# A change to a kernel

A Trainium2 kernel in raw Bass. Each change is traced through the code before it is run; then its result is given, and at the end why.

## The inputs

From the reference program:

~~~python
D_MODEL = 1024
BATCH = 1
SEQ = 512
DEPTH = 1
MEM_LEN = 256
CONV_WIDTH = 512
CONV_K = 3
HG_HEADS = 4
HG_F = 128
HG_I = 128
HG_QK = HG_HEADS * HG_F
HG_WIDTH = HG_HEADS * HG_I
HG_CHUNK = 32
MEM_HEADS = 4
MEM_HEAD_DIM = 128
MEM_WIDTH = MEM_HEADS * MEM_HEAD_DIM
N_BRANCH = 3
BRANCH_WIDTH = 512
D_FF = 4 * D_MODEL
ALPHA = (2.0 * DEPTH) ** 0.25
BETA = (8.0 * DEPTH) ** -0.25
LN_EPS = 1e-5
RMS_EPS = 1e-6
IN_SPLITS = (CONV_WIDTH, CONV_WIDTH, CONV_WIDTH, HG_QK, HG_QK, HG_WIDTH, HG_WIDTH, MEM_WIDTH, D_MODEL, D_MODEL, D_MODEL)
IN_COLS = sum(IN_SPLITS)
kernel_name = "hybrid_conv_hgrn2_memattn_postnorm"
_drawn_inputs = setup_inputs
def setup_inputs(seed: int = 0) -> dict:
    key = jax.random.key(seed)
    ks = jax.random.split(key, 20)
    nrm = jax.random.normal
    f32 = jnp.float32
    return {
        'x': nrm(ks[0], (BATCH, SEQ, D_MODEL), f32),
        'mem': nrm(ks[1], (BATCH, MEM_LEN, D_MODEL), f32),
        'lower_bounds': 0.02 * nrm(ks[2], (DEPTH, HG_QK), f32),
        'w_in': nrm(ks[3], (DEPTH, D_MODEL, IN_COLS), f32) * D_MODEL ** -0.5,
        'conv_w': nrm(ks[4], (DEPTH, CONV_K, CONV_WIDTH), f32) * CONV_K ** -0.5,
        'hg_norm_w': 1.0 + 0.02 * nrm(ks[5], (DEPTH, HG_I), f32),
        'w_mem_k': nrm(ks[6], (DEPTH, D_MODEL, MEM_WIDTH), f32) * D_MODEL ** -0.5,
        'w_mem_v': nrm(ks[7], (DEPTH, D_MODEL, MEM_WIDTH), f32) * (D_MODEL ** -0.5 * BETA),
        'w_branch': nrm(ks[8], (DEPTH, N_BRANCH, BRANCH_WIDTH, D_MODEL), f32) * (BRANCH_WIDTH ** -0.5 * BETA),
        'b_gate': 0.02 * nrm(ks[9], (DEPTH, N_BRANCH * D_MODEL), f32),
        'w_o': nrm(ks[10], (DEPTH, D_MODEL, D_MODEL), f32) * (D_MODEL ** -0.5 * BETA),
        'ln1_g': 1.0 + 0.02 * nrm(ks[11], (DEPTH, D_MODEL), f32),
        'ln1_b': 0.02 * nrm(ks[12], (DEPTH, D_MODEL), f32),
        'w_up': nrm(ks[13], (DEPTH, D_MODEL, D_FF), f32) * (D_MODEL ** -0.5 * BETA),
        'w_down': nrm(ks[14], (DEPTH, D_FF, D_MODEL), f32) * (D_FF ** -0.5 * BETA),
        'ln2_g': 1.0 + 0.02 * nrm(ks[15], (DEPTH, D_MODEL), f32),
        'ln2_b': 0.02 * nrm(ks[16], (DEPTH, D_MODEL), f32),
    }
def setup_inputs(seed=0):
    import zlib
    import numpy as np
    out = dict(_drawn_inputs(seed))
    spreads = {}
    factors = {'mem': 6.068,
     'hg_norm_w': 64.0,
     'w_mem_k': 6.932,
     'w_mem_v': 5.81,
     'b_gate': 8.0,
     'ln1_g': 7.595,
     'ln1_b': 7.854,
     'ln2_g': 8.165,
     'ln2_b': 8.173}
    for name, (base, spread) in spreads.items():
        noise = np.random.default_rng([zlib.crc32(name.encode()), seed]).standard_normal(out[name].shape)
        drawn = base * np.exp(spread * noise) if base else spread * noise
        out[name] = __import__('jax').numpy.asarray(drawn.astype(out[name].dtype))
    for name, factor in factors.items():
        out[name] = (out[name] * factor).astype(out[name].dtype)
    return out
~~~

## The kernel

This version passes the check below. Parts that the changes do not touch are left out, as marked.

~~~python
from contextlib import ExitStack
import concourse.bass as bass
from concourse import mybir
F32 = mybir.dt.float32
F32R = mybir.dt.float32r
U32 = mybir.dt.uint32
ALU = mybir.AluOpType
ACT = mybir.ActivationFunctionType
AX_X = mybir.AxisListType.X
P = 128
T = 512
D = 1024
KD = D // P
M = 256
WID = 512
HEADS = WID // P
TB = T // P
C = 32
NCH = T // C
QD = P // C
DFF = 4 * D
DEPTH = 1
ALPHA = (2.0 * DEPTH) ** 0.25
LN_EPS = 1e-5
RMS_EPS = 1e-6
SCALE = float(P) ** -0.5
SLAB = 2048
MAIN = 4
COL = dict(cb=0, cc=WID, ch=2 * WID, q=3 * WID, f=4 * WID, v=5 * WID, g=6 * WID, mq=7 * WID, gate=8 * WID)
PROJ = ["mq", "f", "q", "v", "g", "cc", "ch", "cb"]
S_PROJ, N_PROJ = 4, len(PROJ)
S_GATE, N_GATE = S_PROJ + 2 * N_PROJ, 6
S_OUT = S_GATE + 3 * N_GATE
S_MLP, N_MLP = S_OUT + 4, 11
G_MLP = DFF // D
M_PROJ, M_GATE = 8, 8 + 2 * 16
M_OUT = M_GATE + 3 * 16
M_MLP = M_OUT + 8
AUX_PRO = [("t%d" % i, 4 + i % 4) for i in range(13)]
AUX_HALF = ([("as%d" % b, 4 + b) for b in range(4)] + [("pt%d" % b, 4 + b) for b in range(4)]
            + [("pv0", 4), ("pv1", 5), ("sc0", 4), ("sc1", 5), ("ko0", 6), ("ko1", 7), ("kv0", 6), ("kv1", 7)]
            + [("out0", 4), ("out1", 5), ("ms0", 6), ("ms1", 7)])
AUX_LN = [("x%d%d" % (b, j), 4 + 2 * (b % 2) + j) for b in range(TB) for j in range(2)]
PRODUCTS = ("m1", "m5", "m6", "m3", "m2", "m7", "m4")
FORM_OF = dict(m1=0, m2=1, m5=2, m7=3, m6=4, m3=5, m4=0)
FORMS = 6
UP_SLABS = 4
PAIRS = 4
DOWN_BANK = dict(m1=4, m6=4, m7=4, m4=4, m5=6, m3=6, m2=0)
DOWN_OPENS = ("m1", "m5", "m2")
LAST_READ = dict(m6="m1", m7="m6", m4="m7", m3="m5")
SHARED = ((2, 0), (2, 1), (3, 0), (0, 0))
LAST_BLOCKS = (2, 3, 0)
LAST_FOUR = (("m7", 0), ("m4", 0), ("m7", 1), ("m4", 1))
def made(g, name, r):
    at = 2 * PRODUCTS.index(name) + r
    if g == G_MLP - 1 and (name, r) in LAST_FOUR:
        at = 2 * len(PRODUCTS) - 4 + LAST_FOUR.index((name, r))
    return 2 * len(PRODUCTS) * g + at + 1
def down_bank(g, name):
    return 2 if g == G_MLP - 1 and name == "m4" else DOWN_BANK[name]
def down_slab(g, name):
    return S_MLP + g * N_MLP + UP_SLABS + PRODUCTS.index(name)
def uses(bank, seq):
    return sum(1 for _, b in seq if b == bank)
class Aux:
    def __init__(self, seq, before):
        self.seq = seq
        self.index = {n: i for i, (n, _) in enumerate(seq)}
        self.bank = dict(seq)
        self.first = sum(len(s) * r for s, r in before)
        self.before = {b: sum(uses(b, s) * r for s, r in before) for b in range(4, 8)}
    def done(self, name, it=0):
        return it * len(self.seq) + (self.first + self.index[name] + 1)
    def earlier(self, name, it=0):
        b = self.bank[name]
        return it * uses(b, self.seq) + (self.before[b] + uses(b, self.seq[:self.index[name]]))
    def read(self, name, it=0):
        return self.earlier(name, it) + 1
PRO = Aux(AUX_PRO, [])
HALF = Aux(AUX_HALF, [(AUX_PRO, 1)])
LNT = Aux(AUX_LN, [(AUX_PRO, 1), (AUX_HALF, 2)])
def build(nc, x, mem, lower_bounds, w_in, conv_w, hg_norm_w, w_mem_k, w_mem_v, w_branch, b_gate, w_o,
          ln1_g, ln1_b, w_up, w_down, ln2_g, ln2_b, out):
    ds = bass.ds
    with ExitStack() as ctx:
        def sb(name, shape, dt=F32):
            return ctx.enter_context(nc.sbuf_tensor(name, shape, dt))
        def sem(name):
            return ctx.enter_context(nc.semaphore(name))
        raw = sb("raw", [P, 2, SLAB])
        w_hi = sb("w_hi", [P, 4, SLAB], F32R)
        w_lo = sb("w_lo", [P, 4, SLAB], F32R)
        x_hi = sb("x_hi", [P, KD, T], F32R)
        x_lo = sb("x_lo", [P, KD, T], F32R)
        y_hi = sb("y_hi", [P, 3 * HEADS, T], F32R)
# ... lines 97 to 102 left out
        PT_ROW = (6, 7, 10, 11)
# ... lines 104 to 110 left out
        def heads2(n):
            return two[:, n, :].rearrange("p (h t) -> p h t", h=2)
# ... lines 113 to 119 left out
        def chunks(buf):
            return buf.rearrange("p h (n c) -> p (h n) c", c=C)
# ... lines 122 to 131 left out
        sc_causal = small[:, 6144:7168].rearrange("p (h b t) -> p h b t", h=2, b=TB)
        mem_k = small[:, 7168:8192].rearrange("p (h m) -> p h m", h=HEADS)
        mem_v = small[:, 8192:9216].rearrange("p (b w) -> p b w", b=2)
        causal_f = small[:, 0:P]
        ones_f = small[:, P:2 * P]
        raw_v = small[:, 256:256 + 2 * SLAB].rearrange("p (e n) -> p e n", e=2)
        merged = small[:, 0:4096].rearrange("p (k t) -> p k t", k=KD)
        ln_par = small[:, 4096:8192].rearrange("p (n d) -> p n d", n=4)
        raw_a = small[:, 0:SLAB]
        raw_b = small[:, SLAB:2 * SLAB]
        raw_c = small[:, 2 * SLAB:3 * SLAB]
        h_kept = small[:, 8192:9216].rearrange("p (j t) -> p j t", j=PAIRS)
        form_hi, form_lo = (y.rearrange("p (f a) t -> p f (a t)", f=FORMS) for y in (y_hi, y_lo))
        ident = sb("ident", [P, P])
        ones = sb("ones", [P, P], F32R)
        scan_keep = sb("scan_keep", [P, T], mybir.dt.uint8)
        causal = sb("causal", [P, P], U32)
        par = sb("par", [P, 41])
        CONV_W, LB, NORM_W = 24, 36, 40
        lbw = sb("lbw", [P, 6, HEADS])
        eps = sb("eps", [P, 2])
        smx = sb("smx", [P, 4, TB, 2])
        decay = sb("decay", [P, 2 * TB, QD])
        decays = sb("decays", [P, 2 * TB, QD + 1])
        stats = sb("stats", [P, 2, 6])
# ... lines 157 to 159 left out
        bank = [ctx.enter_context(nc.psum_tensor("bank%d" % n, [P, T], F32))[:, :] for n in range(8)]
# ... lines 161 to 165 left out
        slab_landed = [sem("slab_landed0"), sem("slab_landed1")]
# ... lines 167 to 169 left out
        slab_hi = sem("slab_hi")
        slab_lo = sem("slab_lo")
# ... lines 172 to 186 left out
        c_landed, sums_made = sem("c_landed"), sem("sums_made")
        up_done, up_read = sem("up_done"), sem("up_read")
        h_squared, form_step, forms_made = sem("h_squared"), sem("form_step"), sem("forms_made")
        forms_hi, forms_ready = sem("forms_hi"), sem("forms_ready")
        kept_hi, kept_ready = sem("kept_hi"), sem("kept_ready")
        down_done, down_read = sem("down_done"), sem("down_read")
# ... lines 193 to 195 left out
        OPERANDS = 10
        def proj_round(half):
            return half * 4 + 2
        def gate_round(i):
            return i * 4 + 10
        OUT_ROUND = 22
        def mlp_round(g):
            return g * 4 + 24
        def main_of(eng, rnd, t):
            eng.wait_ge(tile_done, rnd * MAIN + (t + 1))
            return bank[t % MAIN]
        def main_copied(eng, rnd, t):
            eng.wait_ge(main_read[t % MAIN], rnd + (t // MAIN + 1))
        def aux_of(eng, phase, name, it=0):
            eng.wait_ge(aux_done, phase.done(name, it))
            return bank[phase.bank[name]]
        def aux_copied(eng, phase, name, it=0):
            eng.wait_ge(aux_read[phase.bank[name]], phase.read(name, it))
        block = ctx.enter_context(nc.Block())
        def rows(w):
            return w.rearrange("(k p) c -> p k c", p=P)
        win, wup, wout = rows(w_in[0]), rows(w_up[0]), rows(w_o[0])
        wdn = w_down[0].rearrange("(k two p) c -> p two k c", two=2, p=P)
        def down_block(g, k, n):
            return wdn[:, k - 1, g * PAIRS:(g + 1) * PAIRS, (n - 1) * WID:n * WID]
        def as_block(buf):
            return buf.rearrange("p (k c) -> p k c", k=PAIRS)
# ... lines 223 to 227 left out
        def direct_slab(g, d):
            return S_MLP + g * N_MLP + d if d < UP_SLABS else down_slab(g, "m2")
        @block.sync
        def _(sp):
            def load(s, r, src, k):
                if not isinstance(s, int) or s >= 2:
                    sp.wait_ge(slab_lo, s - 1)
                if len(src.shape) == 4:
                    src = src.rearrange("p k n c -> p k (n c)")
                sp.dma_start(raw[:, r, :].rearrange("p (k c) -> p k c", k=k), src).then_inc(slab_landed[r], 16)
            for j in range(4):
                part = slice(j * 256, (j + 1) * 256)
# ... lines 240 to 248 left out
            def x_load(e):
                part = slice(e * WID, (e + 1) * WID)
                sp.dma_start(x_tok[:, :, part], x_t[:, :, part]).then_inc(x_landed[e], 16)
# ... lines 252 to 255 left out
            for to, rows_of in ((par_rows[0:24], b_gate[0].rearrange("(r p) -> r p", p=P)),
                                (par_rows[24:36], conv_w[0].rearrange("t (r p) -> (t r) p", p=P)),
                                (par_rows[36:40], lower_bounds[0].rearrange("(r p) -> r p", p=P)),
                                (par_rows[40:41], hg_norm_w)):
                sp.dma_start(to, rows_of).then_inc(small_landed, 16)
            with sp.Fori(0, 2) as half:
                for j, name in enumerate(PROJ):
# ... lines 263 to 275 left out
            for e in range(2):
                for h in range(2):
                    load(S_OUT + 2 * e + h, h, wout[:, 4 * h:4 * h + 4, e * WID:(e + 1) * WID], 4)
            def direct(g, d, src, k):
                n = S_MLP + 5 * g + d
                if n < S_MLP + 2:
                    sp.wait_ge(slab_lo, n - 1)
                else:
                    before = 5 * g + d - 2
                    sp.wait_ge(slab_lo, direct_slab(before // 5, before % 5) + 1)
                sp.dma_start(raw[:, n % 2, :].rearrange("p (k c) -> p k c", k=k), src).then_inc(slab_landed[n % 2], 16)
            def up_load(g, j):
                direct(g, j, wup[:, :, g * D + j * 256:g * D + (j + 1) * 256], KD)
            for g in range(G_MLP):
                up_load(g, 0)
                up_load(g, 1)
                if g == 0:
                    sp.wait_ge(merged_split, KD)
                else:
                    sp.wait_ge(slab_lo, down_slab(g - 1, "m4") + 1)
                sp.dma_start(as_block(raw_a), down_block(g, 1, 1)).then_inc(a_landed, 16)
                if g:
                    sp.wait_ge(slab_lo, down_slab(g - 1, "m7") + 1)
                sp.dma_start(as_block(raw_b), down_block(g, 2, 2)).then_inc(b_landed, 16)
                if g == 0:
                    sp.wait_ge(x1_ready, 2 * TB)
                else:
                    sp.wait_ge(sums_made, 4 * g)
                sp.dma_start(as_block(raw_c), down_block(g, 1, 2)).then_inc(c_landed, 16)
                up_load(g, 2)
                up_load(g, 3)
                direct(g, 4, down_block(g, 2, 1), PAIRS)
            def store(b, e):
                part = slice(e * WID, (e + 1) * WID)
                sp.dma_start(out_t[b][:, part], resid[:, b, part]).then_inc(stored, 16)
            for n, (b, e) in enumerate(SHARED):
                if n == 2:
                    sp.wait_ge(y_ready, 1)
                    store(3, 1)
                if n == 3:
# ... lines 316 to 324 left out
        def _(pool):
            chain = [0]
            def after(ins):
                ins.then_inc(pool_chain, 1)
                chain[0] += 1
                pool.wait_ge(pool_chain, chain[0])
# ... lines 331 to 345 left out
            for half in range(2):
                def parts(src, high, low, n, ready):
                    pool.tensor_copy(high, src).then_inc(half_hi, 1)
                    pool.wait_ge(half_hi, n)
                    pool.tensor_tensor(low, src, high.bitcast(F32), ALU.subtract).then_inc(ready, 1)
                if half == 0:
                    for t in range(4):
# ... lines 353 to 377 left out
        def _(act):
            def hi(s, slot, tiles=None):
                r = slot_raw[0]
                if tiles is not None:
                    act.wait_ge(tile_done, tiles)
                act.wait_ge(slab_landed[r], s * 8 - (16 + 8 * r))
                act.activation(w_hi[:, slot, :], raw[:, r, :], ACT.Copy).then_inc(slab_hi, 1)
                slot_raw[0] = 1 - r
            slot_raw = [0]
            def part_hi(slot, part, landed, ready):
                act.wait_ge(landed, 16)
                act.activation(w_hi[:, slot, part], raw[:, slot, part], ACT.Copy).then_inc(ready, 1)
            for j in range(4):
                src = aux_of(act, PRO, "t%d" % j).rearrange("p (k m) -> p k m", k=2)
                act.activation(memt_hi[:, 2 * j:2 * j + 2, :], src, ACT.Copy).then_inc(transposed_hi, 1)
                part_hi(0, slice(j * WID, (j + 1) * WID), front_landed[j], front_hi if j < 3 else slab_hi)
            part_hi(1, slice(0, SLAB // 2), front_landed[4], front_hi)
            part_hi(1, slice(SLAB // 2, SLAB), front_landed[5], slab_hi)
            def value_hi(e):
                act.wait_ge(value_landed[e], 16)
                act.activation(w_hi[:, 2 + e, :], raw_v[:, e], ACT.Copy).then_inc(slab_hi, 1)
            def x_parts(ks):
                for k in ks:
                    act.activation(x_hi[:, k, :], aux_of(act, PRO, "t%d" % (4 + k)), ACT.Copy)\
                        .then_inc(transposed_hi, 1)
# ... lines 403 to 417 left out
            with act.Fori(0, 2) as half:
                s0 = half * N_PROJ + S_PROJ
                rnd = proj_round(half)
                def hi_next(r):
                    hi(s0 + (r + 2), (r + 2) % 4, rnd * MAIN + (2 * r - 2))
# ... lines 423 to 452 left out
                for b in range(TB):
                    act.activation(y_hi[:, PT_ROW[b], :], aux_of(act, HALF, "pt%d" % b, half), ACT.Copy).then_inc(pt_rounded, 1)
                hi_next(3)
                for j in range(2):
                    t = main_of(act, rnd, 6 + j).rearrange("p (b h v) -> p b h v", b=2, h=2)
                    act.activation(v_tok[:, 2 * j:2 * j + 2], t, ACT.Copy).then_inc(main_read[2 + j], 1)
                aux_of(act, HALF, "pv1", half)
                for h in range(2):
                    act.activation(y_hi[:, ds(half * 2 + (8 + h), 1), :], bank[4 + h],
                                   ACT.Copy).then_inc(attn_hi, 1)
                hi_next(4)
                act.wait_ge(operands, half * OPERANDS + 7)
# ... lines 465 to 467 left out
                for h in range(2):
                    act.activation(conv_u[:, h, :], main_of(act, rnd, 10 + h), ACT.Copy)\
                        .then_inc(main_read[2 + h], 1)
                    if h == 0:
                        for g in range(2):
                            t = aux_of(act, HALF, "ko%d" % g, half).rearrange("p (b f) -> p b f", b=TB)
                            act.activation(kout_t[:, g], t, ACT.Copy).then_inc(aux_read[6 + g], 1)
                hi_next(6)
                hi_next(7)
# ... lines 477 to 491 left out
                for h in range(2):
                    act.wait_ge(hgrn_ready, half * 2 + (h + 1))
                    act.activation(y_hi[:, ds(half * 2 + (4 + h), 1), :], o_norm[:, h, :], ACT.Copy)\
                        .then_inc(hgrn_hi, 1)
            def gates(i, last):
                rnd = gate_round(i)
                s0 = i * N_GATE + S_GATE
                free = {0: 0, 1: 2, 2: 4, 3: 8, 4: 10, 5: 12}
                def hi_gate(r):
                    hi(s0 + (r + 2), (r + 2) % 3, rnd * MAIN + free[r])
# ... lines 502 to 512 left out
            def merged_parts(h):
                for k in range(4 * h, 4 * h + 4):
                    act.wait_ge(merge_done, 1 + 2 * KD + k + 1)
                    act.activation(y_hi[:, k, :], merged[:, k, :], ACT.Copy).then_inc(merged_hi, 1)
            with act.Fori(0, 2) as i:
                gates(i, False)
# ... lines 519 to 522 left out
            def norm(n):
                act.wait_ge(var_ready, n + 1)
                act.activation(lnw[:, 0:1], mv[:, 1:2], ACT.Sqrt, bias=eps[:, 0:1]).then_inc(std_ready, 1)
            def x1_parts(b):
                for j in range(2):
                    t = aux_of(act, LNT, "x%d%d" % (b, j)).rearrange("p (k t) -> p k t", k=4)
                    act.activation(x_hi[:, 4 * j:4 * j + 4, b * P:(b + 1) * P], t, ACT.Copy).then_inc(x1_hi, 1)
            norm(0)
            norm(1)
# ... lines 532 to 538 left out
            x1_parts(3)
            def split(s, src):
                act.activation(w_hi[:, (s - S_MLP) % 4, :], src, ACT.Copy).then_inc(slab_hi, 1)
            def direct_hi(g, d):
                n = S_MLP + 5 * g + d
                act.wait_ge(slab_landed[n % 2], 16 * (n // 2 - 1))
                split(direct_slab(g, d), raw[:, n % 2, :])
            def up_hi(g, j):
                if g == 0:
                    act.wait_ge(tile_done, mlp_round(0) * MAIN)
                else:
                    act.wait_ge(down_done, made(g - 1, PRODUCTS[3 + j], 1))
                direct_hi(g, j)
            def down_hi(g, name):
                p = PRODUCTS.index(name)
                if p < UP_SLABS:
                    act.wait_ge(up_done, 8 * g + 2 * p + 2)
                else:
                    act.wait_ge(down_done, made(g, PRODUCTS[p - 4], 1))
                if name == "m2":
                    direct_hi(g, 4)
                    return
                if name == "m1":
                    act.wait_ge(a_landed, 16 * (g + 1))
                elif name == "m3":
                    act.wait_ge(b_landed, 16 * (g + 1))
                else:
                    act.wait_ge(sums_made, 4 * g + ("m5", "m6", "m4", "m7").index(name) + 1)
                split(down_slab(g, name), raw_b if name in ("m3", "m7") else raw_a)
            def even_tile(g, j):
                n = 8 * g + 2 * j
                act.wait_ge(up_done, n + 1)
                if n:
                    act.wait_ge(forms_ready, n // 2)
                act.activation(h_forms[:, 0:2, :], bank[(2 * j) % MAIN].rearrange("p (a t) -> p a t", a=2), ACT.Relu)\
                    .then_inc(up_read, 1)
                act.wait_ge(up_read, n + 1)
                act.activation(h_forms[:, 0:2, :], h_forms[:, 0:2, :], ACT.Square).then_inc(h_squared, 1)
            def odd_tile(g, j):
                n = 8 * g + 2 * j + 1
                act.wait_ge(up_done, n + 1)
                act.activation(h_forms[:, 3:5, :], bank[(2 * j + 1) % MAIN].rearrange("p (a t) -> p a t", a=2), ACT.Relu)\
                    .then_inc(up_read, 1)
                act.wait_ge(up_read, n + 1)
                act.activation(h_forms[:, 2, :], h_forms[:, 4, :], ACT.Square)
                act.activation(h_kept[:, j, :], h_forms[:, 3, :], ACT.Square).then_inc(h_squared, 1)
            def forms_to_hi(g, j):
                act.wait_ge(forms_made, 4 * g + j + 1)
                act.activation(form_hi[:, :, j * 256:(j + 1) * 256], h_forms[:, 1:7, :], ACT.Copy).then_inc(forms_hi, 1)
            def mlp(g):
                if g == 0:
                    up_hi(0, 2)
                up_hi(g, 3)
                for j in range(PAIRS):
                    even_tile(g, j)
                    odd_tile(g, j)
                    down_hi(g, PRODUCTS[j])
                    forms_to_hi(g, j)
                down_hi(g, "m2")
                act.activation(form_hi[:, FORM_OF["m4"], :], h_kept.rearrange("p j t -> p (j t)"), ACT.Copy)\
                    .then_inc(kept_hi, 1)
                down_hi(g, "m7")
                down_hi(g, "m4")
                if g < G_MLP - 1:
                    for j in range(3):
                        up_hi(g + 1, j)
                else:
                    for n, b in enumerate(LAST_BLOCKS):
                        act.wait_ge(var_two, n + 1)
                        act.activation(last_norm[:, n, 1:2], last_norm[:, n, 1:2], ACT.Sqrt, bias=eps[:, 0:1])\
                            .then_inc(std_two, 1)
                        act.activation(last_norm[:, n, 3:4], last_norm[:, n, 0:1], ACT.Copy, scale=-1.0)\
# ... lines 611 to 626 left out
        def _(dve):
            raw_slot = [0]
            def lo(s, slot):
                r = raw_slot[0]
                dve.wait_ge(slab_hi, s + 1)
                dve.tensor_tensor(w_lo[:, slot, :], raw[:, r, :], w_hi[:, slot, :].bitcast(F32), ALU.subtract)\
                    .then_inc(slab_lo, 1)
                raw_slot[0] = 1 - r
            def low_of(dst, src, high):
                return dve.tensor_tensor(dst, src, high.bitcast(F32), ALU.subtract)
            def part_lo(slot, part, high, n, ready):
                dve.wait_ge(high, n)
                low_of(w_lo[:, slot, part], raw[:, slot, part], w_hi[:, slot, part]).then_inc(ready, 1)
            for j in range(4):
                dve.wait_ge(transposed_hi, j + 1)
# ... lines 642 to 651 left out
            def value_lo(e):
                dve.wait_ge(slab_hi, 2 + e + 1)
                low_of(w_lo[:, 2 + e, :], raw_v[:, e], w_hi[:, 2 + e, :]).then_inc(slab_lo, 1)
            def x_parts(ks):
                for k in ks:
                    n = "t%d" % (4 + k)
                    dve.wait_ge(transposed_hi, 4 + k + 1)
                    low_of(x_lo[:, k, :], bank[PRO.bank[n]], x_hi[:, k, :]).then_inc(aux_read[PRO.bank[n]], 1)
            value_lo(0)
            x_parts(range(0, 4))
# ... lines 662 to 679 left out
            CHAIN_HALF = 15
            STATES_HALF = 4
            with dve.Fori(0, 2) as half:
# ... lines 683 to 685 left out
                def link(ins):
                    ins.then_inc(dve_chain, 1)
                    chain[0] += 1
                    return chain[0]
                def linked(n):
                    dve.wait_ge(dve_chain, half * CHAIN_HALF + (3 + n))
                def omlb(h):
                    return lbw[:, 5, ds(half * 2 + h, 1)]
                lo(s0 + 2, 2)
                for h in range(2):
                    dve.wait_ge(qm_rounded, half * 2 + (h + 1))
                    low_of(qm_lo[:, h, :], bank[h], qm_hi[:, h, :]).then_inc(main_read[h], 1)
                lo(s0 + 3, 3)
                for b in range(TB):
# ... lines 700 to 751 left out
                def over(q, width):
                    return decay[:, :, q:q + 1].to_broadcast((P, 2 * TB, width))
# ... lines 754 to 807 left out
                    def tap(n, h=h):
                        return par[:, ds(half * 2 + (CONV_W + 4 * n + h), 1)]
# ... lines 810 to 836 left out
                for h in range(2):
                    r = ds(half * 2 + (4 + h), 1)
                    dve.wait_ge(hgrn_hi, half * 2 + (h + 1))
                    low_of(y_lo[:, r, :], o_norm[:, h:h + 1, :], y_hi[:, r, :]).then_inc(branch_split, 1)
                assert chain[0] == CHAIN_HALF, chain
            def gates(i, last):
                rnd = gate_round(i)
                s0 = i * N_GATE + S_GATE
# ... lines 845 to 860 left out
            def merged_parts(h):
                for k in range(4 * h, 4 * h + 4):
                    dve.wait_ge(merged_hi, k + 1)
                    low_of(y_lo[:, k, :], merged[:, k, :], y_hi[:, k, :]).then_inc(merged_split, 1)
            with dve.Fori(0, 2) as i:
                gates(i, False)
# ... lines 867 to 871 left out
            def ln_link(ins):
                ins.then_inc(ln_step, 1)
                ln_chain[0] += 1
                dve.wait_ge(ln_step, ln_chain[0])
            def half_of(b, e):
                return resid[:, b, e * WID:(e + 1) * WID]
# ... lines 878 to 891 left out
            def stats_of(rnd, t, b, e):
                main_copied(dve, rnd, t)
                st = dve.bn_stats(stats[:, e, :], half_of(b, e))
                if e == 1:
                    ln_link(st)
            def x1_parts(b):
                for j in range(2):
                    dve.wait_ge(x1_hi, 2 * b + j + 1)
                    n = "x%d%d" % (b, j)
                    part = (slice(None), slice(4 * j, 4 * j + 4), slice(b * P, (b + 1) * P))
                    low_of(x_lo[part], bank[LNT.bank[n]].rearrange("p (k t) -> p k t", k=4), x_hi[part])\
                        .then_inc(aux_read[LNT.bank[n]], 1)
            dve.wait_ge(x_again, 16)
            dve.wait_ge(ln_landed, 64)
            def mixed(b, e):
                w = 2 * b + e
                z = resid[:, b, e * WID:(e + 1) * WID]
                dve.scalar_tensor_tensor(z, z, ALPHA, main_of(dve, OUT_ROUND, w), ALU.mult, ALU.add)\
                    .then_inc(main_read[w % MAIN], 1)
# ... lines 911 to 921 left out
            x1_parts(TB - 1)
            steps = [0]
            def step(ins):
                ins.then_inc(form_step, 1)
                steps[0] += 1
                dve.wait_ge(form_step, steps[0])
            def mlp_lo(s, src):
                dve.wait_ge(slab_hi, s + 1)
                low_of(w_lo[:, (s - S_MLP) % 4, :], src, w_hi[:, (s - S_MLP) % 4, :]).then_inc(slab_lo, 1)
            def up_lo(g, j):
                mlp_lo(S_MLP + g * N_MLP + j, raw[:, (S_MLP + 5 * g + j) % 2, :])
            def down_lo(g, name):
                src = raw[:, (S_MLP + 5 * g + 4) % 2, :] if name == "m2" else raw_b if name in ("m3", "m7") else raw_a
                mlp_lo(down_slab(g, name), src)
            def sum_of(g, name):
                to = raw_b if name == "m7" else raw_a
                if name in ("m5", "m7"):
                    dve.wait_ge(c_landed, 16 * (g + 1))
                    other = raw_c
                elif name == "m6":
                    dve.wait_ge(b_landed, 16 * (g + 1))
                    other = raw_b
                else:
                    n = S_MLP + 5 * g + 4
                    dve.wait_ge(slab_landed[n % 2], 16 * (n // 2 - 1))
                    other = raw[:, n % 2, :]
                dve.tensor_tensor(to, to, other, ALU.add).then_inc(sums_made, 1)
            def forms(g, j):
                dve.wait_ge(h_squared, 8 * g + 2 * j + 2)
                a21, a11, a12, m5, m7, m6, m3 = (h_forms[:, n, :] for n in range(7))
                dve.tensor_tensor(m7, a11, a21, ALU.subtract)
                step(dve.tensor_tensor(m5, a21, h_kept[:, j, :], ALU.subtract))
                step(dve.tensor_tensor(m6, m5, a11, ALU.subtract))
                dve.tensor_tensor(m3, m6, a12, ALU.add).then_inc(forms_made, 1)
            def forms_lo(g, j):
                dve.wait_ge(forms_hi, 4 * g + j + 1)
                part = slice(j * 256, (j + 1) * 256)
                low_of(form_lo[:, :, part], h_forms[:, 1:7, :], form_hi[:, :, part]).then_inc(forms_ready, 1)
            def half_two(b, e):
                buf = smx if b < 2 else decay
                at = buf[:].rearrange("p a b c -> p (a b c)") if b < 2 else buf[:].rearrange("p a b -> p (a b)")
                return at[:, 12 * (b % 2) + 6 * e:12 * (b % 2) + 6 * e + 6]
            def both_two(b):
                buf = smx if b < 2 else decay
                at = buf[:].rearrange("p a b c -> p (a b c)") if b < 2 else buf[:].rearrange("p a b -> p (a b)")
                return at[:, 12 * (b % 2):12 * (b % 2) + 12]
            def down_add(g, name, r):
                b = r if name in ("m5", "m7", "m4") else 2 + r
                e = 0 if name in ("m1", "m2", "m4") else 1
                op = ALU.subtract if name in ("m6", "m7") else ALU.add
                dve.wait_ge(resid_ready, b + 1)
                dve.wait_ge(down_done, made(g, name, r))
                if made(g, name, r) > 1:
                    dve.wait_ge(down_read, made(g, name, r) - 1)
                if g == G_MLP - 1 and name == "m7":
                    z = half_of(b, 0)
                    dve.tensor_tensor(z, z, bank[DOWN_BANK[name] + r], ALU.add)
                z = half_of(b, e)
                dve.tensor_tensor(z, z, bank[down_bank(g, name) + r], op).then_inc(down_read, 1)
            def half_stats(g, name, r):
                b = r if name in ("m5", "m7", "m4") else 2 + r
                e = 0 if name in ("m1", "m2", "m4") else 1
                dve.wait_ge(down_read, made(g, name, r))
                ln_link(dve.bn_stats(half_two(b, e), half_of(b, e)))
            def moments(n, b):
                dve.bn_aggr(last_norm[:, n, 0:2], both_two(b)).then_inc(var_two, 1)
            def scales(n):
                dve.wait_ge(std_two, n + 1)
                dve.reciprocal(last_norm[:, n, 2:3], last_norm[:, n, 1:2]).then_inc(scales_ready, 1)
            def own_begin(n, b, e):
                z = half_of(b, e)
                dve.wait_ge(var_two, n + 1)
                dve.scalar_tensor_tensor(z, z, last_norm[:, n, 0:1], ln_par[:, 2, e * WID:(e + 1) * WID],
                                         ALU.subtract, ALU.mult)
            def own_end(n, b, e):
                z = half_of(b, e)
                dve.wait_ge(scales_ready, n + 1)
                dve.scalar_tensor_tensor(z, z, last_norm[:, n, 2:3], ln_par[:, 3, e * WID:(e + 1) * WID],
                                         ALU.mult, ALU.add).then_inc(y_ready, 1)
            def norm_two(n, b):
                dve.bn_aggr(mv[:], both_two(b)).then_inc(var_ready, 1)
                dve.wait_ge(var_ready, TB + n + 1)
                for e in range(2):
                    dve.scalar_tensor_tensor(half_of(b, e), half_of(b, e), mv[:, 0:1],
                                             ln_par[:, 2, e * WID:(e + 1) * WID], ALU.subtract, ALU.mult)
                dve.wait_ge(std_ready, TB + n + 1)
                ln_link(dve.reciprocal(lnw[:, 1:2], lnw[:, 0:1]))
                for e in range(2):
                    dve.scalar_tensor_tensor(half_of(b, e), half_of(b, e), lnw[:, 1:2],
                                             ln_par[:, 3, e * WID:(e + 1) * WID], ALU.mult, ALU.add)\
                        .then_inc(y_ready, 1)
            def mlp(g, last):
                if g == 0:
                    up_lo(0, 2)
                up_lo(g, 3)
                for j in range(PAIRS):
                    forms(g, j)
                    down_lo(g, PRODUCTS[j])
                    forms_lo(g, j)
                    sum_of(g, ("m5", "m6", "m4", "m7")[j])
                for name in ("m1", "m5"):
                    for r in range(2):
                        down_add(g, name, r)
                down_lo(g, "m2")
                dve.wait_ge(kept_hi, g + 1)
                low_of(form_lo[:, FORM_OF["m4"], :], h_kept.rearrange("p j t -> p (j t)"), form_hi[:, FORM_OF["m4"], :])\
                    .then_inc(kept_ready, 1)
                down_add(g, "m6", 0)
                down_lo(g, "m7")
                down_add(g, "m6", 1)
                down_add(g, "m3", 0)
                if last:
                    half_stats(g, "m3", 0)
                down_lo(g, "m4")
                down_add(g, "m3", 1)
                if last:
# ... lines 1038 to 1077 left out
        def _(pe):
            def begin(rnd, t):
                r = rnd + t // MAIN
                if not isinstance(r, int) or r > 0:
                    pe.wait_ge(main_read[t % MAIN], r)
                return bank[t % MAIN]
            def begin_aux(phase, name, it=0):
                n = phase.earlier(name, it)
                if not isinstance(n, int) or n > 0:
                    pe.wait_ge(aux_read[phase.bank[name]], n)
                return bank[phase.bank[name]]
            def slab(s):
                pe.wait_ge(slab_lo, s + 1)
            def three(dst, a, b, first, last, goes_on=False):
                pe.matmul(dst, a[0], b[0], start=first, stop=False, skip_group_check=goes_on)
                pe.matmul(dst, a[0], b[1], start=False, stop=False, skip_group_check=goes_on)
                return pe.matmul(dst, a[1], b[0], start=False, stop=last, skip_group_check=goes_on)
            def w_part(slot, at, n):
                return w_hi[:, slot, at:at + n], w_lo[:, slot, at:at + n]
            def both(hi_, lo_, *at):
                return hi_[at], lo_[at]
            ALL = slice(None)
            def mem_transposed(j):
                pe.wait_ge(mem_landed[j], 16)
                t = begin_aux(PRO, "t%d" % j)
                for k in range(2):
                    for b in range(2):
                        c = (2 * j + k) * P
                        tr = pe.transpose(t[:, (2 * k + b) * P:(2 * k + b + 1) * P], mem_tok[:, b, c:c + P],
                                          ident[:])
                tr.then_inc(aux_done, 1)
            def x_transposed(ks):
                for k in ks:
                    t = begin_aux(PRO, "t%d" % (4 + k))
                    for b in range(TB):
                        tr = pe.transpose(t[:, b * P:(b + 1) * P], x_tok[:, b, k * P:(k + 1) * P], ident[:])
                    tr.then_inc(aux_done, 1)
            def keep_busy(n):
                for _ in range(n):
                    pe.transpose(bank[3][:, 0:P], ident[:], ident[:])
# ... lines 1118 to 1163 left out
            def feature_part(dst, tokens, slot, c):
                for k in range(KD):
                    mm = three(dst[:, tokens], w_part(slot, k * 256 + c * P, P), both(x_hi, x_lo, ALL, k, tokens),
                               k == 0, k == KD - 1)
                return mm
            def feature_tile(rnd, t, slot, c, among=None):
                dst = begin(rnd, t)
                for k in range(KD):
                    mm = three(dst, w_part(slot, k * 256 + c * P, P), both(x_hi, x_lo, ALL, k),
                               k == 0, k == KD - 1)
                    if k == KD - 1:
                        mm.then_inc(tile_done, 1)
                    if among is not None:
                        among(k)
# ... lines 1178 to 1182 left out
                def blk(b):
                    return slice(b * P, (b + 1) * P)
                def slab_tiles(j):
                    slab(s0 + j)
                    for c in range(2):
                        feature_tile(rnd, 2 * j + c, j % 4, c)
# ... lines 1189 to 1241 left out
                def scores_among(h):
                    def step(k):
                        if k != 4:
                            return
                        if h == 0:
                            pe.wait_ge(operands, half * OPERANDS + 8)
                        begin_aux(HALF, "sc%d" % h, half)
                        scores(h).then_inc(aux_done, 1)
                    return step
                def keys_among(k):
                    if k == 4:
                        pe.wait_ge(operands, half * OPERANDS + 9)
                        for h in range(2):
                            t = begin_aux(HALF, "ko%d" % h, half)
                            for b in range(TB):
                                tr = pe.transpose(t[:, blk(b)], lf[:, h, blk(b)], ident[:])
                            tr.then_inc(aux_done, 1)
                def updates_among(k):
                    if k == 3:
                        for h in range(2):
                            main_copied(pe, rnd, 6 + h)
                        for h in range(2):
                            t = begin_aux(HALF, "kv%d" % h, half)
                            for b in range(TB - 1):
                                mm = pe.matmul(t[:, blk(b)], kout_t[:, h, b, :], v_tok[:, b, h, :], start=True,
                                               stop=True)
                            mm.then_inc(aux_done, 1)
# ... lines 1269 to 1317 left out
            def token_chunk(dst, b, e, k, slots):
                return three(dst, both(y_hi, y_lo, ALL, k, slice(b * P, (b + 1) * P)),
                             w_part(slots[e][k // 4], (k % 4) * WID, WID), k == 0, k == KD - 1)
            def token_tiles(rnd, t0, slots, first):
                for b in range(TB):
                    for e in range(2):
                        dst = begin(rnd, t0 + 2 * b + e)
                        for k in range(KD):
                            if b == 0:
                                first(e, k)
                            mm = token_chunk(dst, b, e, k, slots)
                        mm.then_inc(tile_done, 1)
            def x1_transposed(b):
                pe.wait_ge(x1_ready, 2 * (b + 1))
                for j in range(2):
                    t = begin_aux(LNT, "x%d%d" % (b, j))
                    for k in range(4):
                        c = (4 * j + k) * P
                        tr = pe.transpose(t[:, k * P:(k + 1) * P], resid[:, b, c:c + P], ident[:])
                    tr.then_inc(aux_done, 1)
# ... lines 1338 to 1370 left out
            for u in range(4):
                feature_part(bank[u], slice(T // 2, T), u // 2, u % 2).then_inc(up_done, 1)
            def up_tile(g, u):
                n = 8 * g + u
                pe.wait_ge(up_read, n - MAIN + 1)
                if g and u < 2:
                    pe.wait_ge(down_read, made(g - 1, "m2", u))
                s = S_MLP + g * N_MLP + u // 2
                if u % 2 == 0:
                    slab(s)
                feature_part(bank[u % MAIN], slice(0, T), (s - S_MLP) % 4, u % 2).then_inc(up_done, 1)
            def down_part(g, name, r, pairs):
                dst = bank[down_bank(g, name) + r]
                opens = name in DOWN_OPENS or down_bank(g, name) != DOWN_BANK[name]
                slot = (down_slab(g, name) - S_MLP) % 4
                for j in pairs:
                    mm = three(dst, both(form_hi, form_lo, ALL, FORM_OF[name],
                                         slice(j * 256 + r * P, j * 256 + (r + 1) * P)),
                               w_part(slot, j * WID, WID), opens and j == 0, j == PAIRS - 1, not opens)
                return mm
            def down_ready(g, name, r):
                if down_bank(g, name) != DOWN_BANK[name]:
                    pe.wait_ge(up_read, 8 * (g + 1))
                elif name in LAST_READ:
                    pe.wait_ge(down_read, made(g, LAST_READ[name], r))
                elif name == "m2":
                    pe.wait_ge(up_read, 8 * g + 5 + r)
                elif g:
                    pe.wait_ge(down_read, made(g - 1, "m4" if name == "m1" else "m3", r))
            def down(g):
                for name in ("m1", "m5"):
                    slab(down_slab(g, name))
                    for r in range(2):
                        down_ready(g, name, r)
                        for j in range(PAIRS - 1):
                            pe.wait_ge(forms_ready, PAIRS * g + j + 1)
                            down_part(g, name, r, (j,))
                pe.wait_ge(forms_ready, PAIRS * (g + 1))
                for name in ("m1", "m5"):
                    for r in range(2):
                        down_part(g, name, r, (PAIRS - 1,)).then_inc(down_done, 1)
                def row(name, r):
                    slab(down_slab(g, name))
                    if name == "m4":
                        pe.wait_ge(kept_ready, g + 1)
                    down_ready(g, name, r)
                    down_part(g, name, r, range(PAIRS)).then_inc(down_done, 1)
                for name in PRODUCTS[2:5 if g == G_MLP - 1 else 7]:
                    for r in range(2):
# ... lines 1420 to 1427 left out
_INS = ["x", "mem", "lower_bounds", "w_in", "conv_w", "hg_norm_w", "w_mem_k", "w_mem_v", "w_branch", "b_gate",
        "w_o", "ln1_g", "ln1_b", "w_up", "w_down", "ln2_g", "ln2_b"]
def kernel(**inputs):
# ... lines 1431 to 1436 left out
    for name in _INS:
        a = _np.ascontiguousarray(inputs[name])
        arrays[f"in_{name}_dram"] = a
        args.append(nc.dram_tensor(f"in_{name}_dram", a.shape, _mybir.dt.from_np(a.dtype), kind="ExternalInput").ap())
    args.append(nc.dram_tensor("out_dram", inputs["x"].shape, _mybir.dt.float32, kind="ExternalOutput").ap())
# ... lines 1442 to 1445 left out
~~~

## The check

Each version is built for the chip and then run in the instruction-level simulator with its race detector on. The run must end, and the outputs must be finite and agree with the reference within bounds. A version can fail by a data race, a semaphore race, a deadlock, NaN or inf, wrong values, a read of memory that it has not written, or a refusal by the build. The simulator fills memory that was never written with NaN and refuses most reads of bytes that still belong to an earlier tile.

## Change 1, to the kernel above

~~~diff
--- before.py
+++ after.py
@@ -57,6 +57,9 @@
     if g == G_MLP - 1 and (name, r) in LAST_FOUR:
         at = 2 * len(PRODUCTS) - 4 + LAST_FOUR.index((name, r))
     return 2 * len(PRODUCTS) * g + at + 1
+SUMS = ("m5", "m6", "m7", "m4")
+def aside(g, name):
+    return g == G_MLP - 1 and name == "m2"
 def down_bank(g, name):
     return 2 if g == G_MLP - 1 and name == "m4" else DOWN_BANK[name]
 def down_slab(g, name):
@@ -141,6 +144,7 @@
         raw_b = small[:, SLAB:2 * SLAB]
         raw_c = small[:, 2 * SLAB:3 * SLAB]
         h_kept = small[:, 8192:9216].rearrange("p (j t) -> p j t", j=PAIRS)
+        aside_hi, aside_lo = (t[:, 0:PAIRS, :].rearrange("p k c -> p (k c)") for t in (x_hi, x_lo))
         form_hi, form_lo = (y.rearrange("p (f a) t -> p f (a t)", f=FORMS) for y in (y_hi, y_lo))
         ident = sb("ident", [P, P])
         ones = sb("ones", [P, P], F32R)
@@ -295,12 +299,12 @@
                     sp.wait_ge(slab_lo, down_slab(g - 1, "m4") + 1)
                 sp.dma_start(as_block(raw_a), down_block(g, 1, 1)).then_inc(a_landed, 16)
                 if g:
-                    sp.wait_ge(slab_lo, down_slab(g - 1, "m7") + 1)
+                    sp.wait_ge(sums_made, 4 * g)
                 sp.dma_start(as_block(raw_b), down_block(g, 2, 2)).then_inc(b_landed, 16)
                 if g == 0:
                     sp.wait_ge(x1_ready, 2 * TB)
                 else:
-                    sp.wait_ge(sums_made, 4 * g)
+                    sp.wait_ge(slab_lo, down_slab(g - 1, "m7") + 1)
                 sp.dma_start(as_block(raw_c), down_block(g, 1, 2)).then_inc(c_landed, 16)
                 up_load(g, 2)
                 up_load(g, 3)
@@ -551,6 +555,12 @@
                 direct_hi(g, j)
             def down_hi(g, name):
                 p = PRODUCTS.index(name)
+                if aside(g, name):
+                    n = S_MLP + 5 * g + 4
+                    act.wait_ge(up_done, 8 * (g + 1))
+                    act.wait_ge(slab_landed[n % 2], 16 * (n // 2 - 1))
+                    act.activation(aside_hi, raw[:, n % 2, :], ACT.Copy).then_inc(slab_hi, 1)
+                    return
                 if p < UP_SLABS:
                     act.wait_ge(up_done, 8 * g + 2 * p + 2)
                 else:
@@ -563,8 +573,8 @@
                 elif name == "m3":
                     act.wait_ge(b_landed, 16 * (g + 1))
                 else:
-                    act.wait_ge(sums_made, 4 * g + ("m5", "m6", "m4", "m7").index(name) + 1)
-                split(down_slab(g, name), raw_b if name in ("m3", "m7") else raw_a)
+                    act.wait_ge(sums_made, 4 * g + SUMS.index(name) + 1)
+                split(down_slab(g, name), raw_b if name == "m3" else raw_c if name == "m7" else raw_a)
             def even_tile(g, j):
                 n = 8 * g + 2 * j
                 act.wait_ge(up_done, n + 1)
@@ -595,6 +605,7 @@
                     down_hi(g, PRODUCTS[j])
                     forms_to_hi(g, j)
                 down_hi(g, "m2")
+                act.wait_ge(down_done, made(g, "m1", 1))
                 act.activation(form_hi[:, FORM_OF["m4"], :], h_kept.rearrange("p j t -> p (j t)"), ACT.Copy)\
                     .then_inc(kept_hi, 1)
                 down_hi(g, "m7")
@@ -931,14 +942,18 @@
             def up_lo(g, j):
                 mlp_lo(S_MLP + g * N_MLP + j, raw[:, (S_MLP + 5 * g + j) % 2, :])
             def down_lo(g, name):
-                src = raw[:, (S_MLP + 5 * g + 4) % 2, :] if name == "m2" else raw_b if name in ("m3", "m7") else raw_a
-                mlp_lo(down_slab(g, name), src)
+                src = raw[:, (S_MLP + 5 * g + 4) % 2, :] if name == "m2" else raw_b if name == "m3" else raw_a
+                if aside(g, name):
+                    dve.wait_ge(slab_hi, down_slab(g, name) + 1)
+                    low_of(aside_lo, src, aside_hi).then_inc(slab_lo, 1)
+                    return
+                mlp_lo(down_slab(g, name), raw_c if name == "m7" else src)
             def sum_of(g, name):
-                to = raw_b if name == "m7" else raw_a
-                if name in ("m5", "m7"):
+                to = raw_c if name == "m7" else raw_a
+                if name == "m5":
                     dve.wait_ge(c_landed, 16 * (g + 1))
                     other = raw_c
-                elif name == "m6":
+                elif name in ("m6", "m7"):
                     dve.wait_ge(b_landed, 16 * (g + 1))
                     other = raw_b
                 else:
@@ -1018,11 +1033,20 @@
                     forms(g, j)
                     down_lo(g, PRODUCTS[j])
                     forms_lo(g, j)
-                    sum_of(g, ("m5", "m6", "m4", "m7")[j])
+                    if j == 0:
+                        sum_of(g, "m5")
+                    elif j == 1:
+                        sum_of(g, "m6")
+                        sum_of(g, "m7")
+                    elif j == 2:
+                        sum_of(g, "m4")
+                if last:
+                    down_lo(g, "m2")
                 for name in ("m1", "m5"):
                     for r in range(2):
                         down_add(g, name, r)
-                down_lo(g, "m2")
+                if not last:
+                    down_lo(g, "m2")
                 dve.wait_ge(kept_hi, g + 1)
                 low_of(form_lo[:, FORM_OF["m4"], :], h_kept.rearrange("p j t -> p (j t)"), form_hi[:, FORM_OF["m4"], :])\
                     .then_inc(kept_ready, 1)
@@ -1386,7 +1410,8 @@
                 for j in pairs:
                     mm = three(dst, both(form_hi, form_lo, ALL, FORM_OF[name],
                                          slice(j * 256 + r * P, j * 256 + (r + 1) * P)),
-                               w_part(slot, j * WID, WID), opens and j == 0, j == PAIRS - 1, not opens)
+                               (aside_hi[:, j * WID:(j + 1) * WID], aside_lo[:, j * WID:(j + 1) * WID])
+                               if aside(g, name) else w_part(slot, j * WID, WID), opens and j == 0, j == PAIRS - 1, not opens)
                 return mm
             def down_ready(g, name, r):
                 if down_bank(g, name) != DOWN_BANK[name]:
~~~

### Trace

1. The diff, hunk by hunk.
- `SUMS` and `aside(g, name)` are added; `aside` is true only for g = 3, "m2".
- `aside_hi` and `aside_lo` are views of `x_hi`/`x_lo`, k 0..3, shape [P, 2048].
- SP: the waits in front of the `raw_b` and `raw_c` loads are exchanged (`sums_made`, `slab_lo`).
- ACT `down_hi`: the aside path writes `aside_hi`; m7 now reads `raw_c`; the sums index changes.
- ACT `mlp`: a wait on `down_done` stands before the form 0 write.
- DVE `down_lo` and `sum_of`: m7's sum is built in `raw_c`, and m2 of g = 3 goes to `aside_lo`.
- DVE `mlp`: sums run in the order m5, m6, m7, m4; `down_lo(3, "m2")` moves ahead of the down adds.
- PE `down_part`: m2 of g = 3 reads the aside views.

2. Views. `x_hi` is [P, 8, 512] F32R. `[:, 0:4, :]` is contiguous and flattens to 4·512 = 2048 = SLAB, the size of `raw[:, n % 2, :]`. The ACT copy to F32R has the form used for `w_hi`. `low_of` bitcasts the high part to F32, as it does for `form_hi`. PE reads `aside_hi[:, j * WID:(j + 1) * WID]`, j = 0..3: 512 columns at 0, 512, 1024, 1536, the offsets that `w_part(slot, j * WID, WID)` uses. All operands are in SBUF from partition 0. No allocation grows.

3. Does each sum still hold the right blocks? `raw_a` = (1,1), `raw_b` = (2,2), `raw_c` = (1,2), and the direct slab is (2,1).
- Before: m5 = a + c; m6 = that + b; m4 = that + slab; m7 = b + c in `raw_b`.
- After: j=0 gives a += c. j=1 gives a += b, then c += b. j=2 gives a += slab.

m7 is still (1,2) + (2,2). m3 wants plain (2,2), and `raw_b` is now never overwritten by a sum. The operands agree.

4. Counts on `sums_made`. For g = 0, DVE raises it to 1 (m5), 2 (m6), 3 (m7), 4 (m4). ACT waits `4 * g + SUMS.index(name) + 1`: m5 1, m6 2, m7 3, m4 4. For g = 3 the values are 13, 14, 15, 16. They match the issue order, and every increment is DVE's.

5. Hazards around j=1 on DVE. `down_lo(g, "m5")` waits for `slab_hi` of m5, so ACT has read `raw_a` after sum m5 before sum m6 rewrites it. That wait also covers DVE's own read-after-write on `raw_a`: ACT read only after `sums_made` 4g+1. Sum m7 follows sum m6 with no wait between. Does it need m6's result? It reads `raw_c` and `raw_b`, while m6 wrote `raw_a`, so it does not. `raw_c` was filled by DMA, and DVE waited for `c_landed` 16(g+1) in sum m5. `b_landed` is waited for again here. Sum m5's read of `raw_c` is finished before sum m7 writes it: `sums_made` reached 4g+1 before ACT's m5 high part, whose `slab_hi` DVE has waited for.

6. j=2: `down_lo(g, "m6")` waits for ACT's high part of m6, itself made after `sums_made` ≥ 4g+2. Sum m4 may then rewrite `raw_a`. It waits for the direct slab with the unchanged formula. j=3: ACT and DVE read `raw_b` for m3 unaltered. ACT's m7 read of `raw_c` waits for 4g+3, and DVE's waits for `slab_hi`.

7. Does the `raw_b` load for g+1 overtake m3? Take g = 1: `sums_made` ≥ 4 is met at j=2 of g = 0, while `down_lo(0, "m3")` comes at j=3. Alone, that wait would be too weak. SP, however, first passes `sp.wait_ge(slab_lo, down_slab(g - 1, "m4") + 1)` for the `raw_a` load. `slab_lo` counts in DVE's order m1, m5, m6, m3, m2, m7, m4, so m3's low part is finished, and ACT's high part before it. That line closes the question for b.

8. The `raw_c` load for g+1: its readers and writer in g are sum m5, sum m7, ACT m7 and `down_lo` m7. The wait is `down_slab(g - 1, "m7") + 1`, and the m4 wait already passed is later still. For g = 0 the `x1_ready` 8 wait stays; it guards `ln_par` rows 0 and 1, which share `small[:, 4096:6144]` with `raw_c`. Rows 2 and 3, used by the final norm, begin at 6144, so sum m7 does not touch them.

9. Does `aside_hi` overwrite inputs still in use? PE's up matmuls of g = 3 read all of `x_hi` and `x_lo`. ACT waits for `up_done` ≥ 32. Each g has u = 0..7, each with one increment on the tile's last matmul, so 32 is tile 31 complete. The Trainium skill's TensorE page states that MATMULs complete in program order, so all earlier reads have finished. The down products read `form_hi/form_lo`, that is `y_hi/y_lo`. DVE's old reads of `x_hi` in `x1_parts` precede its `sums_made` increments, for which ACT has waited.

10. `aside_lo` over `x_lo`: DVE waits for `slab_hi` of m2, which ACT raises after `up_done` 32, so the same order reaches DVE. PE waits `slab(down_slab(g, name))` in `row("m2")` before reading either view. The source slab n = S_MLP+19 is waited for by ACT with the `direct_hi` formula, and no later direct load exists.

11. The dropped wait. The old m2 path waited for `made(g, "m1", 1)`, which protected both m1's w slot and form 0 (`FORM_OF` m1 = m4 = 0). In g = 3 the slot is not written by m2. Form 0 is protected by the new `act.wait_ge(down_done, made(g, "m1", 1))`, value 14·3+2 = 44. DVE writes `form_lo` 0 after `kept_hi`, so it follows too. m7 (p = 5) still waits for m5, whose slot it shares: local indices 9 and 5. m4 (10) waits for m6 (6).

12. Can moving `down_lo(3, "m2")` make a cycle? DVE needs `slab_hi` of m2. ACT needs only `up_done` 32, already passed in `odd_tile(3, 3)`, and the landed slab. Neither needs a down add of g = 3. PE's m1 and m5 last parts need `forms_ready` 16, which DVE raises before that `down_lo`. ACT's wait for 44 needs those m1 matmuls, and their bank waits are on g = 2 reads. Next, DVE adds m1 and m5, then waits for `kept_hi` 4. No loop appears.

13. Counter order after the move: `slab_lo` still goes m3, m2, m7, m4, one step each, and ACT's `slab_hi` order is unchanged. `made()` and the banks are unaltered. SP's loads for g+1 need only g's work, while sum m7 at j=1 needs `b_landed`, which sum m6 already needed there.

14. Parts of `down` and `mlp` for the last group, and some buffer views, are left out; whether an unseen line uses `x_hi` or `x_lo` as scratch late is not guessed at.

15. Weighing: no printed line gives a fault. The riskiest new access is ACT's write of `aside_hi` over `x_hi`, closed by `act.wait_ge(up_done, 8 * (g + 1))`. The exchanged SP waits are closed by the earlier m4 wait. The forecast is a pass.

Verdict before the run: it passes the check (chance of passing: 90 in 100).

### Result

The version passed the check. It also gave the right result on a Trainium2 chip.

## Why change 1 passed

A near version failed with a data race:

~~~text
RaceCondition: Single-core race (core 0)
WRITE(y_hi) without proper synchronization with prior op READ(y_hi) which is PE instruction #3841, but this WRITE is only synchronized with PE instructions through #3839.
Prior Instruction I-5804 :  PE Matmult out=[dt.float32@bank4_set:[[512, 128], [1, 512]]] in=[dt.float32r@w_lo_set+2048:[[8192, 128], [1, 512]], dt.float32r@y_hi_set:[[6144, 128], [1, 128]]] start_tensor_calc=False stop_tensor_calc=False tile_size=(128, 128) tile_position=(0, 0) 
[cut]
~~~

From that version to this one:

~~~diff
--- before.py
+++ after.py
@@ -606,4 +606,5 @@
                     forms_to_hi(g, j)
                 down_hi(g, "m2")
+                act.wait_ge(down_done, made(g, "m1", 1))
                 act.activation(form_hi[:, FORM_OF["m4"], :], h_kept.rearrange("p j t -> p (j t)"), ACT.Copy)\
                     .then_inc(kept_hi, 1)
~~~

The place that could most easily have broken is form 0. `FORM_OF` gives both m1 and m4 the value 0, so ACT's kept write `form_hi[:, FORM_OF["m4"], :]` lands on the bytes that PE's m1 matmuls read. Before the change, m2's `down_hi` waited for `made(g, "m1", 1)` through `PRODUCTS[p - 4]`. For g = 3 the aside branch returns before that line, after waiting only for `up_done` 32 and the landed slab. The added `act.wait_ge(down_done, made(g, "m1", 1))`, value 44 for g = 3, restores the order.

The near version differs only by lacking that line. Its message names a write of `y_hi` against PE instruction #3841, synchronized only through #3839. That matmul writes bank4 and reads 128 columns at the start of `y_hi` and `w_lo` at offset 2048. This fits m1 of g = 3, r = 0, j = 0: its slot is (33 + 4) % 4 = 1, and 1 · 2048 = 2048. The message does not print the writer; it is likely the kept write.

The deciding rule, shown by the code and the message, is that a wait for the last up tile does not cover later down matmuls. The `x_hi` overwrite is held by `up_done` 32, and the reloads of `raw_b` and `raw_c` by SP's earlier m4 wait.

The trace in hindsight. The forecast was right. Step 11 decided it: it named both things the dropped wait protected, m1's slot and form 0, and closed form 0 with the new wait at 14·3 + 2 = 44, which is exactly the line the near version lacks. Step 14 rested on left-out lines of `down` and `mlp`; the result shows that no unseen line makes this version fail in the simulator, and the separate chip run gave the right result. Step 15 ranked the `x_hi` overwrite as the riskiest access, while the known near failure is in `y_hi`, which step 11 had covered.

To carry over. When a product's operand is moved to another buffer and its branch returns early, list everything the skipped wait ordered, including a later write on the same engine, such as form 0 here, and check that each still has a wait.
